# A change to a kernel

A Trainium2 kernel in raw Bass. Each change is traced through the code before it is run; then its result is given, and at the end why.

## The inputs

From the reference program:

~~~python
D_MODEL = 1024
BATCH = 1
SEQ = 256
DEPTH = 1
GRID_W = 64
CTX_LEN = 256
RET_HEADS = 8
RET_QK_DIM = 128
RET_V_DIM = 256
RET_QK = RET_HEADS * RET_QK_DIM
RET_V = RET_HEADS * RET_V_DIM
RET_CHUNK = 128
ROPE_BASE = 10000.0
CONV_DIM = D_MODEL
CONV_WIDTH = 31
N_BRANCHES = 2
N_GROUPS = 4
EXPERTS_PER_GROUP = 8
N_EXPERTS = N_GROUPS * EXPERTS_PER_GROUP
EXPERT_TOP_K = 2
EXPERT_FF = 512
LN_EPS = 1e-5
ALPHA = (2.0 * DEPTH) ** 0.25
BETA = (8.0 * DEPTH) ** -0.25
Q_OFF = 0
K_OFF = Q_OFF + RET_QK
V_OFF = K_OFF + RET_QK
G_OFF = V_OFF + RET_V
GLU_OFF = G_OFF + RET_V
GATE_OFF = GLU_OFF + 2 * CONV_DIM
IN_COLS = GATE_OFF + N_BRANCHES * D_MODEL
EPS = 1e-6
CHUNK = 128
GM_GROUPS = 8
GM_GROUP_DIM = 64
GM_WIDTH = GM_GROUPS * GM_GROUP_DIM
WINDOW = 128
Q_HEADS = 8
KV_HEADS = 2
Q_PER_KV = Q_HEADS // KV_HEADS
HEAD_DIM = 64
ATTN_WIDTH = Q_HEADS * HEAD_DIM
KV_WIDTH = KV_HEADS * HEAD_DIM
REL_BUCKETS = 32
REL_MAX_EXACT = REL_BUCKETS // 2
REL_MAX_DIST = 128
TOP_K = 2
def setup_inputs(seed=0):
    out = dict(first_inputs(seed))
    for name, value in second_inputs(seed + 1).items():
        if name != "x":
            out[name + "_2"] = value
    return out
def setup_inputs(seed=0):
    import zlib
    import numpy as np
    out = dict(_drawn_inputs(seed))
    spreads = {}
    factors = {'b_ada': 6.688,
     'b_in': 5.553,
     'conv_dw_b': 8.0,
     'conv_ln_g': 26.888,
     'conv_ln_b': 50.034,
     'b_conv_out': 39.945,
     'b_mix_out': 13.141,
     'b_router_grp': 23.813,
     'b_router_exp': 27.188,
     'ln2_b': 2.965,
     'attn_norm_g_2': 3.647,
     'gm_v_norm_g_2': 31.41,
     'gm_b_spatial_2': 20.75,
     'attn_sinks_2': 34.176,
     'router_group_b_2': 26.672,
     'router_expert_b_2': 31.264,
     'ln1_b': 3.247,
     'ffn_norm_g_2': 8.0,
     'router_group_w_2': 3.119,
     'router_expert_w_2': 3.538,
     'expert_w_gate_2': 2.738}
    for name, (base, spread) in spreads.items():
        noise = np.random.default_rng([zlib.crc32(name.encode()), seed]).standard_normal(out[name].shape)
        drawn = base * np.exp(spread * noise) if base else spread * noise
        out[name] = __import__('jax').numpy.asarray(drawn.astype(out[name].dtype))
    for name, factor in factors.items():
        out[name] = (out[name] * factor).astype(out[name].dtype)
    return out
~~~

## The kernel

This version passes the check below. Parts that the changes do not touch are left out, as marked.

~~~python
from contextlib import ExitStack
import numpy as np
import concourse.bass as bass
from concourse import mybir
F32 = mybir.dt.float32
ALU = mybir.AluOpType
ACT = mybir.ActivationFunctionType
AX = mybir.AxisListType
P = 128
D = 1024
L = 256
DT = D // P
LT = L // P
# ... lines 14 to 67 left out
CCOLS, NC = columns(("ident", 128), ("ones", 128), ("pick", 9), ("cos", 256), ("sin", 256), ("dpos", 512),
# ... lines 69 to 117 left out
        before = [v for v in range(w) if loads[v]["bay"] == x["bay"]]
# ... lines 119 to 122 left out
def build(nc, a):
    jobs, J, loads, last_of = make_jobs()
    first_of_moe = [J[f"moe{n}", 0, 0] for n in range(2)]
    with ExitStack() as ctx:
# ... lines 127 to 136 left out
        uT = sb("uT", [P, DT, L])
# ... lines 138 to 157 left out
        pick, b_ada = lead[:, DT * 2:DT * 2 + 2], lead[:, DT * 2 + 2:DT * 2 + 50]
        lgs = sb("lgs", [P, 6, 16])
        wctx = sb("wctx", [P, LT, 2, 8])
        mv = sb("mv", [P, LT, HEADS, 2])
        rstd = sb("rstd", [P, LT * HEADS])
        bst = sb("bst", [P, LT, 18])
        rs = sb("rs", [P, L])
        rt = biasr[:, :, :].rearrange("p a n -> p (a n)")
        def flat(t):
            return t[:, :, :].rearrange("p a n -> p (a n)")
        bays = [ring[:, i, :] for i in range(RING)] + [flat(RA), flat(Vc), flat(KQ), ZC[:, 0:BLK]]
        SPLIT = 7 * 512
        bays.append((extra[:, :], flat(uT)[:, 0:BLK - SPLIT], SPLIT))
        SPARE_SPLIT = 2560
        bays.append((flat(small)[:, DT * (512 + SLOTS):], flat(V)[:, SPARE_SPLIT:], SPARE_SPLIT))
        def weights(W, at, n):
            if isinstance(W, tuple):
                return W[0][:, at:at + n] if at < W[2] else W[1][:, at - W[2]:at - W[2] + n]
            return W[:, at:at + n]
        def W_of(j):
            return bays[loads[j["w"]]["bay"]]
        WIDE = 512 + SLOTS
        xsc = small[:, :, :].rearrange("p a n -> p (a n)")[:, 0:DT * WIDE].rearrange("p (k n) -> p k n", k=DT)
        dead = const[:, CCOLS["cos"]:CCOLS["cos"] + 2560]
        xs = dead[:, 0:512].rearrange("p (k n) -> p k n", k=DT)
        Ek = dead[:, 512:1024].rearrange("p (q n) -> p q n", q=4)
        G = dead[:, 1024:2048].rearrange("p (c t n) -> p c t n", c=4, t=LT)
        hid = dead[:, 2048:2304]
        hts = dead[:, 2304:2560].rearrange("p (c m) -> p c m", c=2)
        mw = flat(V)
        ys, S = mw[:, 0:512], mw[:, 512:768]
        Sk = mw[:, 768:1280].rearrange("p (k n) -> p k n", k=2)
        placer = mw[:, 1280:1792].rearrange("p (k n) -> p k n", k=2)
        weightr = mw[:, 1792:2304].rearrange("p (k n) -> p k n", k=2)
        diag = mw[:, 1280:2304].rearrange("p (v q n) -> p v q n", v=2, q=4)
        sg = mw[:, 2304:2560]
        slotcol, slotcol_n = wctx[:, 0, 0, 0:1], wctx[:, 0, 0, 1:2]
        xs_n = dead[:, 512:768].rearrange("p (k n) -> p k n", k=DT)
        ys_n, S_n = dead[:, 768:1024], dead[:, 1024:1280]
        sg_n, hid_n, hts_n = dead[:, 1280:1408], dead[:, 1408:1536], dead[:, 1536:1664]
        order_of = mw[:, 768:937].rearrange("p (s e) -> p s e", s=13)
        order_by = mw[:, 1024:1193].rearrange("p (s e) -> p s e", s=13)
        lgT = mw[:, 768:1024]
        uTf = flat(uT)
# ... lines 202 to 207 stand in the diff
        final_row = uTf[:, 1024:2048]
        hot, rel = flat(Kc)[0:32, 0:384], flat(Kc)[0:32, 384:384 + QH]
        outside = extra[0:QH, 3072:3456]
        relb = outside
        pT = ZC[:, 0:2 * QH * P]
        gu, aT, bT = conv[:, 0:4, :], conv[:, 4:8, :], Eqd
        q2, k2, v2 = RA[:, 0:4, :], RA[:, 4, :], RA[:, 5, :]
        ws = S0f.rearrange("p (g t) -> p g t", g=8)
        idle = flat(V)[:, 0:2 * P]
        warm = table[:, P - 1:P]
        tab = table[:, :].bitcast(mybir.dt.int32)
        ctxT, ucT = RA[:, 0:DT], RA[:, DT:2 * DT]
        Kct = flat(Kc).rearrange("p (a n) -> p a n", a=LT)
        Vct = flat(Vc).rearrange("p (a n) -> p a n", a=LT)
        Vt = flat(V).rearrange("p (a n) -> p a n", a=LT)
        On = flat(RA).rearrange("p (a n) -> p a n", a=LT)
        adaR = rawf.rearrange("p (a n) -> p a n", a=2)
        swapped = Ph
        u_sums = [kw, Pc] + [extra[:, D * i:D * (i + 1)].rearrange("p (a n) -> p a n", a=4) for i in range(3)]
        w_sums = [ring[:, SUM_BAY, D * i:D * (i + 1)].rearrange("p (a n) -> p a n", a=4) for i in range(4)] + [raw]
        k_sums = [home[:, 4 * i:4 * i + 4, :] for home in (V, Vc) for i in range(4)]
        retT, gT, mT, SQ = Vc, V, kT, qT
        yT = kT
        raw2 = rawf.rearrange("p (a n) -> p a n", a=LT)
        PP = [ctx.enter_context(nc.psum_tensor(f"PP{i}", [P, 4, L], F32)) for i in range(2)]
        MB = [ctx.enter_context(nc.psum_tensor(f"MB{i}", [P, 2, L], F32)) for i in range(4)]
        held = J["mix", 0, 0]["pair"]
        assert held == J["out2", 0, 0]["pair"]
        bank = [flat(PP[(held + i // 2) % 2])[:, 512 * (i % 2):512 * (i % 2 + 1)] for i in range(4)]
        gate_n, y_n, up_n, turned_n = bank[0][:, L:L + P], bank[3][:, 0:L], bank[3][:, L:L + P], bank[3][:, L + P:2 * L]
        spread = (bank[3], flat(MB[2]))
        acc = [[flat(MB[2 * t + g]) for g in range(2)] for t in range(LT)]
        yt_pair = 1 - J["u2", 0, 0]["pair"]
        def yt_at(k):
            return PP[yt_pair][:, k, :] if k < 4 else MB[(k - 4) // 2][:, k % 2, :]
        rank_at = bank[2][:, 0:96]
        def row_part(t, part):
            if part == 2:
                return bank[t][:, P:2 * P]
            return flat(MB[2 * t + part])[:, 0:(4 - part) * P]
        PARTS_AT = (0, 512, 896, 1024)
        PPt = [p[:, :, :].rearrange("p a n -> p (a n)").rearrange("p (a n) -> p a n", a=LT) for p in PP]
        relb_d = nc.dram_tensor("relb_d", [QH, P, 384], F32, kind="Internal")
        RT, end = columns(("lt", 72), ("cr", 36), ("nc", 36), ("gd", 8), ("e2", 2), ("gm", 2), ("gw", 2), ("cm", 2), ("eq", 8), ("c", 8),
                        ("top", 16), ("idx", 4), ("i8", 16), ("w1", 2), ("w2", 2), ("tmp", 64), ("mean", 4), ("rd", 2), ("nm", 2),
                        ("A", 128), ("M", 64), ("zero", 32), ("cnt", 32), ("inc", 32), ("off", 32), ("val", 64), ("prod", 128),
                        ("pos", 4), ("ovf", 32), ("xinc", 32), ("xfirst", 32), ("adj", 32), ("t1", 32), ("ex", 8), ("win", 8),
                        ("posp", 4), ("mx", 8), ("sk", 8), ("den", 8))
# ... lines 256 to 261 left out
        def r_(name):
            return rt[:, RT[name]:RT[name] + widths[name]]
# ... lines 264 to 269 left out
        ident, ones = cst("ident", P), cst("ones", P)
# ... lines 271 to 273 left out
        job_done = sem("job_done")
        pair_free = [sem("pair_free0"), sem("pair_free1")]
        dve_own, act_own = sem("dve_own"), sem("act_own")
# ... lines 277 to 304 left out
        n2 = {k: sem(f"n2_{k}") for k in ("centre", "rows_a", "rows_v", "turned", "y_a", "y_v", "sq_a", "sq_v", "sum_ps",
                                          "rooted", "u_scaled", "u2_scaled", "res", "gate_ps", "gate_kept")}
# ... lines 307 to 377 left out
            def link(self, ins):
                self.n += 1
                ins.then_inc(self.sem, 1)
                self.eng.wait_ge(self.sem, self.n)
# ... lines 382 to 390 left out
        def _(sp):
# ... lines 392 to 459 left out
            for n in FIRST_MOE0:
# ... lines 461 to 463 left out
                elif loads[w]["bay"] == 5:
                    sp.wait_ge(ret_turned, 6)
                elif loads[w]["bay"] == 6:
                    job_wait(sp, J["cout", 1, 0])
                elif loads[w]["bay"] == 7:
                    sp.wait_ge(b2["relb_dram"], 16)
                    sp.wait_ge(sums_ps, 1)
                elif loads[w]["bay"] == SPARE:
# ... lines 472 to 478 left out
            for w in range(at[2], at[3]):
# ... lines 480 to 482 left out
                elif bay == 3:
                    sp.wait_ge(b2["b_ps"], 2)
                elif bay == 6:
                    job_wait(sp, J["pa", 0, 1])
                elif bay == 5:
                    job_wait(sp, J["out2", 1, 0])
                elif bay == SPARE:
# ... lines 490 to 492 left out
            for q, (done, nth) in enumerate((("rows", 1), ("rows", 2), ("rows", 3))):
                sp.wait_ge(fin[done], nth)
                sp.dma_start(a["out"][q // 2, :, (q % 2) * 512:(q % 2 + 1) * 512], Kct[:, q // 2, (q % 2) * 512:(q % 2 + 1) * 512]
# ... lines 496 to 498 left out
        def _(pool):
# ... lines 500 to 521 left out
            pool.wait_ge(n2["centre"], 1)
# ... lines 523 to 529 left out
            last = Kct[:, 1, 512:1024]
            say(pool, nc.gpsimd.tensor_tensor(last, last, final_row[:, 512:1024], ALU.mult), fin["scaled"], 2)
        @block.scalar
        def _(act):
# ... lines 534 to 656 left out
            def route_and_experts(n):
# ... lines 658 to 660 left out
                nc.scalar.activation(r_("rd"), r_("rd"), ACT.Sqrt, bias=cst("eps", 2)[:, n:n + 1]).then_inc(m["root_out"], 1)
                act.wait_ge(m["rs_ready"], n + 1)
                for part in (2, 0, 1):
                    for t in range(LT):
                        rows = Kct[:, t, PARTS_AT[part]:PARTS_AT[part + 1]]
                        if n == 0:
                            ins = nc.scalar.activation(rows, row_part(t, part), ACT.Identity, scale=r_("rd")[:, t:t + 1],
                                                       bias=r_("nm")[:, t:t + 1])
                        else:
                            ins = nc.scalar.activation(rows, row_part(t, part), ACT.Copy, scale=r_("rd")[:, t:t + 1])
# ... lines 671 to 674 left out
                if n == 0:
                    act.wait_ge(n2["gate_ps"], 1)
                    nc.scalar.activation(gate_row, bank[3], ACT.Copy, scale=float(D)).then_inc(n2["gate_kept"], 1)
# ... lines 678 to 688 left out
                def keep_first(half, expert):
# ... lines 690 to 697 left out
                    elif half == 1:
# ... lines 699 to 736 left out
                for k in range(E - 1):
# ... lines 738 to 762 left out
                    for nth, (w, kind, _) in enumerate(steps[k + 1] if k + 2 < E else [(WINDOWS[n], "M", 0)]):
                        place = 32 + k + 1 if nth else k + 1
                        at = act.value_load(tab[0:1, place:place + 1], min_val=0, max_val=512)
                        if nth == 0:
                            if n == 0 and k in (1, 3, 5, 7):
                                act.wait_ge(m["x_kept"], k + 3)
                            elif n == 1 and k < 2:
# ... lines 770 to 789 left out
            def rows_root(n):
                nc.scalar.activation(warm, cst("eps", 1), ACT.Sqrt)
                act.wait_ge(moe[n]["var_in"], 2 * n + 2)
                nc.scalar.activation(r_("rd"), r_("rd"), ACT.Sqrt, bias=cst("eps", 2)[:, n:n + 1]).then_inc(moe[n]["root_out"], 1)
            route_and_experts(0)
            rows_root(0)
            act.wait_ge(n2["centre"], 1)
            for g in range(2):
                nc.scalar.activation(Kct[:, 0, g * 512:(g + 1) * 512], acc[0][g], ACT.Identity, scale=r_("rd")[:, 0:1],
                                     bias=r_("nm")[:, 0:1]).then_inc(n2["rows_a"], 1)
            for b in (0, 2):
                act.wait_ge(n2["turned"], b + 1)
                for k in (2 * b, 2 * b + 1):
                    ins = nc.scalar.activation(yT[:, k, :], yt_at(k), ACT.Identity, scale=fold[:, 5, k:k + 1], bias=fold[:, 6, k:k + 1])
                ins.then_inc(n2["y_a"], 1)
# ... lines 805 to 808 left out
            for b in (0, 2):
                nc.scalar.activation(SQ[:, 2 * b:2 * b + 2, :], hT[:, 2 * b:2 * b + 2, :], ACT.Square).then_inc(n2["sq_a"], 1)
            act.wait_ge(n2["sum_ps"], 1)
            nc.scalar.activation(rs[:, :], MB[3][:, 0, :], ACT.Sqrt, bias=cst("eps", 2)[:, 1:2]).then_inc(n2["rooted"], 1)
# ... lines 813 to 816 left out
            act.wait_ge(n2["u2_scaled"], 1)
# ... lines 818 to 842 left out
            nc.scalar.activation(Kct[:, 1, 512:1024], acc[1][1], ACT.Copy, scale=r_("rd")[:, 1:2]).then_inc(fin["scaled"], 1)
            act.wait_ge(fin["scaled"], 2)
            act.dma_start(a["out"][1, :, 512:1024], Kct[:, 1, 512:1024]).then_inc(out_done, 16)
        @block.tensor
        def _(pe):
            def job(j, tiles=None, between=None, at_half=None):
# ... lines 849 to 858 left out
                elif kind in ("cm8", "cm8c", "cm4"):
# ... lines 860 to 874 left out
                elif kind in ("tm8", "tm8c"):
# ... lines 876 to 883 left out
                elif kind == "kv":
# ... lines 885 to 990 left out
            def token_products(i):
                parts = range(2) if i >= R7 else range(1)
                for p in range(7):
# ... lines 994 to 997 left out
                    elif n >= 7 * G7 + 4:
# ... lines 999 to 1053 left out
            def turn_ret(b):
# ... lines 1055 to 1057 left out
                for i in range(4):
                    for t in range(LT):
                        ins = pe.transpose(MB[2 * (b % 2) + i // 2][:, i % 2, t * P:(t + 1) * P],
                                           On[:, t, b * 512 + i * P:b * 512 + (i + 1) * P], ident)
# ... lines 1062 to 1066 left out
            def keep_clock(n, spare):
                for _ in range(n):
                    pe.matmul(spare[:, 0:P], ident, ones, start=True, stop=True)
# ... lines 1070 to 1078 left out
            def turn_mixed(half):
                pe.wait_ge(mix_in, half + 1)
                for k in range(4 * half, 4 * half + 4):
                    for t in range(LT):
                        ins = pe.transpose(MB[k // 2][:, k % 2, t * P:(t + 1) * P], m_rows[:, t, k * P:(k + 1) * P], ident)
# ... lines 1084 to 1087 left out
            def last_projection(n, src):
# ... lines 1089 to 1103 left out
                def turn(k):
                    for t in range(LT):
                        at = row_part(t, 2) if k == 7 else row_part(t, k // 4)[:, (k % 4) * P:(k % 4 + 1) * P]
                        ins = pe.transpose(at, hT[:, k, t * P:(t + 1) * P], ident)
# ... lines 1108 to 1114 left out
                def between(nth):
# ... lines 1116 to 1123 left out
                    elif nth == 1:
# ... lines 1125 to 1127 left out
                    elif nth == 2:
                        pe.wait_ge(m["tile_in"], 8 * n + 6)
                        turn(6)
                    elif nth == 4:
                        pe.wait_ge(m["tile_in"], 8 * n + 7)
                        turn(5)
                        route_tiles(5, 7)
                    else:
                        pe.wait_ge(m["tile_in"], 8 * n + 8)
                        route_tiles(7, 8)
                        turn(7)
                job(j, tiles=m["tile_ps"], between=between)
                if n == 0:
                    for k in range(DT):
                        g = k // 4
                        ins = pe.matmul(bank[3][SLOTS * g:SLOTS * (g + 1), (k % 4) * P:(k % 4 + 1) * P], ones[:, 0:SLOTS],
                                        gate_diag[:, k, :], start=True, stop=True, tile_position=(0, SLOTS * g))
                    ins.then_inc(n2["gate_ps"], 1)
            def route_and_experts(n):
                m, E = moe[n], EXPERTS[n]
                keep_clock(ROUTE_WAIT, bank[2][:, P:2 * P])
                pe.wait_ge(m["hot_ready"], n + 1)
                M, tri = r_("M"), cst("tri", P)
                pe.matmul(rank_at[:, 0:E], tri, M[:, 0:E], start=True, stop=True)
                pe.matmul(rank_at[:, E:2 * E], tri, M[:, E:2 * E], start=True, stop=False)
                pe.matmul(rank_at[:, E:2 * E], ones, M[:, 0:E], start=False, stop=True)
                for t in range(LT):
                    ins = pe.matmul(rank_at[:, 2 * E:3 * E], ones, M[:, t * E:(t + 1) * E], start=t == 0, stop=t == 1)
                ins.then_inc(m["ranks"], 1)
                def gather(c, half, out):
                    for k in range(4 * half, 4 * half + 4):
                        for t in range(LT):
                            ins = pe.matmul(out[:, (k % 4) * P:(k % 4 + 1) * P], Kct[:, t, k * P:(k + 1) * P], G[:, c % 4, t, :],
                                            start=t == 0, stop=t == 1)
                    ins.then_inc(m["gathered"], 1)
                def scatter(t, done=None, first=False):
                    for g in range(2):
                        rows = slice(SLOTS * g, SLOTS * (g + 1))
                        ins = pe.matmul(acc[t][g], S[rows, t * P:(t + 1) * P], ys[rows, :], start=first, stop=done == "acc_done",
                                        tile_position=(SLOTS * g, 0))
                        if done is not None:
                            ins.then_inc(m[done], 1)
                def scatter_n(part, before):
                    if before:
                        pe.wait_ge(m["scattered"], before)
                    for t, g in ((part, 0), (part, 2), (1 - part, 1), (1 - part, 3)):
                        rows = slice(NARROW * g, NARROW * (g + 1))
                        pe.matmul(acc[t][g // 2][:, (g % 2) * L:(g % 2 + 1) * L], S_n[rows, t * P:(t + 1) * P], ys_n[rows, :],
                                        start=False, stop=False, tile_position=(NARROW * g, 0)).then_inc(m["scattered"], 1)
                def residual(k):
# ... lines 1178 to 1183 stand in the diff
                            pe.wait_ge(m["x_kept"], UNITS_BEFORE[n] + early + k // 4)
                        for g in range(2):
                            ins = pe.matmul(bank[q][SLOTS * g:SLOTS * (g + 1), 0:L], x[:, k, :],
                                            weights(W, k * 512 + g * 256, 256), start=k == 0,
                                            stop=k == DT - 1, tile_position=(0, SLOTS * g))
                    return ins
                def gate_or_up_n(out, W):
                    for k in range(DT):
                        for g in range(4):
                            ins = pe.matmul(out[NARROW * g:NARROW * (g + 1), :], xs_n[:, k, :], weights(W, k * 512 + g * P, P),
                                            start=k == 0, stop=k == DT - 1, tile_position=(0, NARROW * g))
                    return ins
                def turn_hidden_n(k):
                    pe.wait_ge(m["hid_ready"], k + 1)
                    pe.transpose(turned_n, hid_n, ident).then_inc(m["ht_ps"], 1)
                def down_n(k, W):
                    pe.wait_ge(m["ht_ready"], k + 1)
                    for c in range(4):
                        for g in range(4):
                            ins = pe.matmul(y_n[NARROW * g:NARROW * (g + 1), :], hts_n[:, NARROW * c:NARROW * (c + 1)],
                                            weights(W, c * D + g * L, L), start=c == 0, stop=c == 3, tile_position=(0, NARROW * g))
                    return ins
                def turn_hidden(k):
                    pe.wait_ge(m["hid_ready"], k + 1)
                    for c in range(2):
                        ins = pe.transpose(bank[1][:, L + c * P:L + (c + 1) * P], hid[:, c * P:(c + 1) * P], ident)
                    ins.then_inc(m["ht_ps"], 1)
                def down(k, W):
                    pe.wait_ge(m["ht_ready"], k + 1)
                    for c in range(4):
                        for g in range(2):
                            ins = pe.matmul(bank[2][SLOTS * g:SLOTS * (g + 1), :],
                                            hts[:, c % 2, SLOTS * (c // 2):SLOTS * (c // 2 + 1)],
                                            weights(W, c * D + g * 512, 512), start=c == 0, stop=c == 3,
                                            tile_position=(0, SLOTS * g))
                    return ins
                pe.wait_ge(m["u_rows"], n + 1)
                keep_clock(RANK_WAIT, flat(MB[3]))
                if n == 0:
                    pe.wait_ge(n2["gate_kept"], 1)
                pe.wait_ge(m["g_ready"], CHUNKS_BEFORE[n] + 1)
                for half in range(2):
                    gather(0, half, spread[half])
                def gather_more(units):
# ... lines 1228 to 1259 left out
                        else:
                            turn_hidden_n(w)
                for k in range(E - 1):
                    jg, ju, jd = (J[f"moe{n}", 3 * k + q, 0] for q in range(3))
                    if k:
                        pe.wait_ge(m["xs_ready"], steps[k][-1][0])
                    w_wait(pe, jg["w"])
                    for _, kind, _ in steps[k]:
                        if kind == "M":
                            ins = gate_or_up(0, W_of(jg), xs if k else x_first, None if k else 1)
                        else:
                            ins = gate_or_up_n(gate_n, W_of(jg))
                    ins.then_inc(job_done, 1)
                    if k == 1:
                        pe.wait_ge(m["diag_ready"], n + 1)
                        pe.wait_ge(m["x_kept"], UNITS_BEFORE[n] + (6 if n else 4))
                        for v in range(2):
                            ins = pe.matmul(spread[v], ones, diag[:, v].rearrange("p q n -> p (q n)"), start=True, stop=True)
                        if n == 0:
                            ins = pe.matmul(flat(MB[3]), ones, stat_diag.rearrange("p q n -> p (q n)"), start=True, stop=True)
                        ins.then_inc(m["bc_ps"], 1)
                    w_wait(pe, ju["w"])
                    for _, kind, _ in steps[k]:
                        if kind == "M":
                            ins = gate_or_up(1, W_of(ju), xs if k else x_first)
                        else:
                            pe.wait_ge(m["y_kept"], steps[k - 1][-1][0] + 2)
                            ins = gate_or_up_n(up_n, W_of(ju))
                    ins.then_inc(job_done, 1)
                    if k == 0 and n == 0:
                        gather_more((2,))
                        turn_hidden(k)
                        gather_more((3,))
                    elif k == 0:
                        gather_more((2, 3))
                        turn_hidden(k)
                        gather_more((4, 5))
                    else:
                        if k == 1:
                            pe.wait_ge(m["bc_kept"], 2 + n)
                            if n == 1:
                                gather_more((6,))
                        scatter_step(steps[k - 1], 0)
                        turn_step(steps[k])
# ... lines 1304 to 1314 stand in the diff
                    for w, kind, _ in steps[k]:
                        if kind == "M":
                            ins = down(w, W_of(jd))
                        else:
                            ins = down_n(w, W_of(jd))
                    ins.then_inc(job_done, 1)
                wg, wu, wd = (bays[x] for x in tail_bays(n))
                def up_halves(W, arrived):
                    for k in range(DT):
                        if k % 4 == 0:
                            pe.wait_ge(m["wu_rest" if k else "wu_full"], arrived)
                        for g in range(2):
                            ins = pe.matmul(bank[1][SLOTS * g:SLOTS * (g + 1), 0:L], xs[:, k, :],
                                            weights(W, k * 512 + g * 256, 256), start=k == 0,
                                            stop=k == DT - 1, tile_position=(0, SLOTS * g))
                    return ins
                def down_half(half, W):
                    for c in range(4):
                        for g in range(2):
                            ins = pe.matmul(bank[2 + half][SLOTS * g:SLOTS * (g + 1), 0:L],
                                            hts[:, c % 2, SLOTS * (c // 2):SLOTS * (c // 2 + 1)],
                                            weights(W, c * D + g * 512 + half * L, L), start=c == 0, stop=c == 3,
                                            tile_position=(0, SLOTS * g))
                    return ins
                T = pe.value_load(tab[0:1, 64:65], min_val=1, max_val=9)
                with pe.Fori(0, T) as i:
                    k = i + WINDOWS[n]
                    pe.wait_ge(m["xs_ready"], k)
                    pe.wait_ge(m["wg_full"], i * 16 + 16)
                    gate_or_up(0, wg, xs).then_inc(m["gate_done"], 1)
                    up_halves(wu, i * 16 + 16).then_inc(m["up_done"], 1)
                    pe.wait_ge(m["y_kept"], i * 2 + (WINDOWS[n] + 1))
                    pe.wait_ge(m["s_ready"], k)
                    scatter(0)
                    turn_hidden(k)
                    scatter(1, "scattered")
                    pe.wait_ge(m["ht_ready"], k + 1)
                    pe.wait_ge(m["wd_full"], i * 16 + 16)
                    down_half(0, wd).then_inc(m["down_done"], 1)
                    pe.wait_ge(m["wd_rest"], i * 16 + 16)
                    down_half(1, wd).then_inc(m["down_done"], 1)
                pe.wait_ge(m["s_ready"], T + WINDOWS[n])
                for half in range(2):
                    pe.wait_ge(m["y_kept"], T * 2 + (WINDOWS[n] + half))
                    for t in range(LT):
                        for g in range(2):
                            rows = slice(SLOTS * g, SLOTS * (g + 1))
                            ins = pe.matmul(acc[t][g][:, half * L:(half + 1) * L], S[rows, t * P:(t + 1) * P],
# ... lines 1363 to 1368 left out
            for k in range(DT):
                if k % 4 == 0:
                    pe.wait_ge(n2["rows_a"], k // 4 + 1)
                    pe.wait_ge(n2["rows_v"], k // 4 + 1)
                for t in range(LT):
                    ins = pe.transpose(yt_at(k)[:, t * P:(t + 1) * P], Kct[:, t, k * P:(k + 1) * P], ident)
                if k % 2:
                    ins.then_inc(n2["turned"], 1)
            def square_mean():
                pe.wait_ge(n2["sq_v"], 1)
                pe.matmul(MB[3][:, 0, :], ones, SQ[:, 2, :], start=True, stop=True).then_inc(n2["sum_ps"], 1)
            def half_turned(b):
                pe.wait_ge(n2["y_a"], b)
                pe.wait_ge(n2["y_v"], b)
            w_wait(pe, J["u2", 0, 0]["w"])
            deep_job(J["u2", 0, 0], yT, {0: lambda: half_turned(1), 4: lambda: half_turned(2), 5: square_mean})
            pe.wait_ge(n2["u_scaled"], 2)
# ... lines 1386 to 1408 left out
            def attn_turn(qb):
                pe.wait_ge(b2["p_ready"], qb + 1)
                i = 0
                for h in range(QH):
                    for kb in range(0 if qb else 1, 2):
                        ins = pe.transpose(flat(MB[i // 4])[:, (i % 4) * P:(i % 4 + 1) * P], Kc[:, h, kb * P:(kb + 1) * P], ident)
# ... lines 1415 to 1444 left out
        def _(dve):
# ... lines 1446 to 1494 left out
            link(V_.reciprocal(lgs[:, 2, :], lgs[:, 2, :]))
# ... lines 1496 to 1535 left out
            def rope(r):
                dst = (qT, kT)[r // 2][:, 4 * (r % 2):4 * (r % 2) + 4, :]
                of = raw if r < 2 else dst
                cos4, sin4 = (cst(n, L).unsqueeze(1).to_broadcast([P, 4, L]) for n in ("cos", "sin"))
# ... lines 1540 to 1543 left out
            def with_bias(j, n, dst):
                job_wait(dve, j)
                dve.wait_ge(bias_full[n % 2], 16 * (n // 2 + 1))
                evac(j, V_.tensor_tensor(dst, PPt[j["pair"]], biasr[:, n % 2, :].unsqueeze(1).to_broadcast([P, LT, 512]), ALU.add))
# ... lines 1548 to 1575 left out
            def add_product(i, p):
# ... lines 1577 to 1579 left out
                if src == "k":
                    at = lambda half: slice(4 * b + 2 * half, 4 * b + 2 * half + 2)
                    lat, ctx = [kT[:, at(half), :] for half in range(2)], [Kc[:, at(half), :] for half in range(2)]
                    bias = [vec[:, VCOLS["b_k"] + 4 * b + 2 * half:VCOLS["b_k"] + 4 * b + 2 * half + 2].unsqueeze(2).to_broadcast([P, LT, L])
                            for half in range(2)]
                else:
                    at = lambda half: slice(512 * b + 256 * half, 512 * b + 256 * (half + 1))
                    lat, ctx = [Vt[:, :, at(half)] for half in range(2)], [Vct[:, :, at(half)] for half in range(2)]
                    bias = [biasr[:, b % 2, 256 * half:256 * (half + 1)].unsqueeze(1).to_broadcast([P, LT, 256]) for half in range(2)]
# ... lines 1589 to 1664 left out
            link(V_.reciprocal(rstd[:, :], rstd[:, :]))
# ... lines 1666 to 1671 left out
            def add_token_product(i, p):
# ... lines 1673 to 1684 left out
                elif p == 2:
                    link(V_.tensor_copy(o22, M) if src == "ret" else V_.tensor_tensor(o22, M, bias_step, ALU.add))
                    ins = V_.tensor_tensor(o12, o21, o22, ALU.add)
                elif p == 3:
# ... lines 1689 to 1702 left out
            for b in range(4):
                for p in range(7):
# ... lines 1705 to 1707 left out
                    elif 2 <= p < 6:
# ... lines 1709 to 1712 left out
            for b in range(4):
                for p in range(7):
# ... lines 1715 to 1717 left out
                    elif b == 0 and p in (0, 1):
# ... lines 1719 to 1729 left out
            def centre():
                ln_wait(dve, "mean", 1)
                for half in range(2):
                    h = slice(4 * half, 4 * half + 4)
                    V_.tensor_tensor(conv[:, h, :], conv[:, h, :], MB[0][:, 0:1, :].to_broadcast([P, 4, L]), ALU.subtract
# ... lines 1735 to 1738 left out
            def divide():
                ln_wait(dve, "rooted", 1)
                ln_wait(dve, "centred", 2)
                link(V_.reciprocal(rs[:, :], rs[:, :]))
                for half in range(2):
                    h = slice(4 * half, 4 * half + 4)
                    ln_say(dve, V_.tensor_tensor(conv[:, h, :], conv[:, h, :], rs[:, :].unsqueeze(1).to_broadcast([P, 4, L]),
# ... lines 1746 to 1750 left out
            for p in range(7):
# ... lines 1752 to 1757 left out
                elif p < 5:
# ... lines 1759 to 1771 left out
            for b in range(2):
# ... lines 1773 to 1775 left out
                evac(j, V_.tensor_tensor(raw2, PPt[j["pair"]], biasr[:, b, :].unsqueeze(1).to_broadcast([P, LT, 512]), ALU.add))
# ... lines 1777 to 1780 left out
            def fold_router(n):
                m, cols = moe[n], GROUPS + EXPERTS[n]
                per_d = lambda x: x.unsqueeze(2).to_broadcast([P, DT, cols])
# ... lines 1784 to 1788 left out
                V_.tensor_tensor(gate_diag, ident.unsqueeze(1).to_broadcast([P, DT, P]),
                                 modT[:, 0, 40:48].unsqueeze(2).to_broadcast([P, DT, P]), ALU.mult)
# ... lines 1791 to 1839 left out
            def route(n):
# ... lines 1841 to 1847 left out
                if n == 0:
                    say(dve, V_.tensor_copy(r_("rd"), mean[:, :, 1]), m["var_in"], 2 * n + 1)
                else:
                    link(V_.tensor_tensor(r_("rd"), mean[:, :, 0], mean[:, :, 0], ALU.mult))
                    say(dve, V_.tensor_tensor(r_("rd"), r_("rd"), mean[:, :, 1], ALU.add), m["var_in"], 2 * n + 1)
# ... lines 1853 to 1860 left out
                link(V_.reciprocal(r_("rd"), r_("rd")))
                for t in range(LT):
                    ins = V_.scalar_tensor_tensor(lt[:, t, :], raw_at[:, 2 * t, 0:cols] if n else lt[:, t, :], r_("rd")[:, t:t + 1],
                                                  rowc("rb1", cols) if n else r_("cr"), ALU.mult, ALU.add)
                if n == 0:
                    V_.scalar_tensor_tensor(r_("nm"), mean[:, :, 0], -1.0, r_("rd"), ALU.mult, ALU.mult).then_inc(m["rs_ready"], 1)
# ... lines 1867 to 1872 left out
                over_g = lambda x: r_(x).unsqueeze(2).to_broadcast([P, LT, GROUPS])
                link(V_.tensor_reduce(r_("gm"), lg4, AX.X, ALU.max))
                link(V_.tensor_tensor(eq, lg4, over_g("gm"), ALU.is_equal))
                link(V_.scalar_tensor_tensor(c, eq, -64.0, cst("slot", GROUPS).unsqueeze(1).to_broadcast([P, LT, GROUPS]), ALU.mult, ALU.add))
# ... lines 1877 to 1879 left out
                link(V_.scalar_tensor_tensor(tmp.rearrange("p t (g n) -> p t g n", g=GROUPS), eq.unsqueeze(3).to_broadcast([P, LT, GROUPS, EG]),
# ... lines 1881 to 1892 left out
                link(V_.tensor_tensor(r_("A")[:, 0:4 * E].rearrange("p (q n) -> p q n", q=4), iota[:, 0:E].unsqueeze(1).to_broadcast([P, 4, E]),
                                      r_("idx").unsqueeze(2).to_broadcast([P, 4, E]), ALU.is_equal))
# ... lines 1895 to 1904 left out
                both = lambda x: x.unsqueeze(1).to_broadcast([P, LT, E])
# ... lines 1906 to 1915 left out
                def of_tokens(out):
                    link(V_.tensor_tensor(prod, A, val.unsqueeze(1).to_broadcast([P, 2, LT, E]), ALU.mult))
                    link(V_.tensor_reduce(out, prod.rearrange("p k t n -> p (k t) n"), AX.X, ALU.add))
                of_tokens(r_("pos"))
                def assigned_rows(c):
# ... lines 1921 to 1924 left out
                    link(V_.tensor_tensor(Ek, iota.unsqueeze(1).to_broadcast([P, 4, P]),
                                          r_("pos").unsqueeze(2).to_broadcast([P, 4, P]), ALU.is_equal))
                    V_.tensor_tensor(G[:, c % 4], Ek[:, 0:2], Ek[:, 2:4], ALU.add).then_inc(m["g_ready"], 1)
                R = E - FIXED
                along = lambda x: x.unsqueeze(1).to_broadcast([P, R, R])
                across = lambda x: x.unsqueeze(2).to_broadcast([P, R, R])
# ... lines 1931 to 1985 left out
                over_e = lambda x: x.unsqueeze(1).to_broadcast([P, J8, E])
                over_j = lambda x: x.unsqueeze(2).to_broadcast([P, J8, E])
# ... lines 1988 to 1997 left out
                link(V_.tensor_scalar(r_("win"), r_("win"), 512.0, None, ALU.min))
                if n == 0:
                    V_.tensor_copy(tab[0:1, 0:E], e_("off")[0:1])
                    V_.tensor_copy(tab[0:1, 72:73], iota[0:1, E - 1:E])
                    V_.tensor_copy(tab[0:1, 96:97], e_("off")[0:1, E - 1:E])
                else:
                    V_.tensor_copy(tab[0:1, 0:E], o_("offs")[0:1])
                    V_.tensor_copy(tab[0:1, 96:97], o_("offs")[0:1, E - 1:E])
                    V_.tensor_scalar(tab[0:1, 32:32 + 8], o_("offs")[0:1, 0:8], float(SLOTS), 512.0, ALU.add, ALU.min)
                V_.tensor_copy(tab[0:1, 73:81], r_("ex")[0:1])
                V_.tensor_copy(tab[0:1, 97:105], r_("win")[0:1])
                say(dve, V_.tensor_scalar(tab[0:1, 64:65], e_("xinc")[0:1, E - 1:E], 1.0, None, ALU.add), m["items_ready"], 2 * n + 1)
                dve.wait_ge(m["exp_out"], n + 1)
                link(V_.tensor_reduce(r_("gw"), t2("gd", GROUPS), AX.X, ALU.add))
                link(V_.scalar_tensor_tensor(r_("w1"), r_("e2"), 1.0, r_("gw"), ALU.add, ALU.mult))
                link(V_.reciprocal(r_("w1"), r_("w1")))
                link(V_.tensor_tensor(r_("w2"), r_("w1"), r_("e2"), ALU.mult))
                if n == 0:
                    link(V_.tensor_tensor(e_("adj"), e_("xfirst"), iota[:, 0:E], ALU.subtract))
                    link(V_.tensor_scalar(e_("adj"), e_("adj"), float(SLOTS), float(SLOTS * (E - 1)), ALU.mult, ALU.add))
                    link(V_.tensor_scalar(e_("t1"), iota[:, 0:E], float(SLOTS), None, ALU.mult))
                    link(V_.scalar_tensor_tensor(val, rank, float(D), both(e_("t1")), ALU.mult, ALU.add))
                    link(V_.scalar_tensor_tensor(t2("tmp", E), rank, SLOTS / D, both(e_("adj")), ALU.is_ge, ALU.mult))
                else:
                    link(V_.tensor_tensor(e_("t1"), o_("base"), o_("cap"), ALU.add))
                    link(V_.scalar_tensor_tensor(e_("adj"), e_("xfirst"), float(SLOTS), e_("t1"), ALU.mult, ALU.subtract))
                    link(V_.tensor_scalar(e_("adj"), e_("adj"), float(SLOTS * (WINDOWS[n] + 1)), None, ALU.add))
                    link(V_.scalar_tensor_tensor(val, rank, float(D), both(o_("base")), ALU.mult, ALU.add))
                    link(V_.tensor_tensor(t2("tmp", E), val, both(e_("t1")), ALU.is_ge))
                    link(V_.tensor_tensor(t2("tmp", E), t2("tmp", E), both(e_("adj")), ALU.mult))
                link(V_.tensor_tensor(val, val, t2("tmp", E), ALU.add))
                def linked(ins, k, step):
                    ins.then_inc(m["step"], 1)
                    stepped[0] += 1
                    dve.wait_ge(m["step"], k * 3 + step if k is not None else stepped[0])
                stepped = [0]
                def hidden(k, looped=None):
                    linked(V_.tensor_scalar(slotcol, slotcol, float(SLOTS), None, ALU.add), looped, 1)
                    dve.wait_ge(m["sg_ready"], k + 1)
                    V_.tensor_tensor(hid, bank[1][:, 0:L], sg, ALU.mult).then_inc(m["hid_ready"], 1)
                job_wait(dve, J[f"moe{n}", 1, 0])
                hidden(0)
                of_tokens(r_("posp"))
                if n == 0:
# ... lines 2042 to 2047 stand in the diff
                ins.then_inc(m["diag_ready"], 1)
                def step_hidden(w, kind, since):
                    at = slotcol if kind == "M" else slotcol_n
                    if kind == "N" and since == w:
                        since += 1
                    linked(V_.tensor_scalar(at, at, float(SLOTS * since), None, ALU.add), None, 1)
                    dve.wait_ge(m["sg_ready"], w + 1)
                    if kind == "M":
                        ins = V_.tensor_tensor(hid, bank[1][:, 0:L], sg, ALU.mult)
                    else:
                        ins = V_.tensor_tensor(hid_n, up_n, sg_n, ALU.mult)
                    ins.then_inc(m["hid_ready"], 1)
                if n == 0:
                    for c in range(2, CHUNKS[0]):
                        assigned_rows(c)
                def residual(t):
                    link(V_.tensor_tensor(hT[:, t, :], hT[:, t, :], stat_rows[:, 0, :], ALU.mult))
                    link(V_.tensor_tensor(hT[:, t, :], hT[:, t, :], stat_rows[:, 1, :], ALU.add))
                    say(dve, V_.tensor_scalar(hT[:, t, :], hT[:, t, :], fold[:, 2, t:t + 1], fold[:, 3, t:t + 1], ALU.mult, ALU.add),
                        n2["res"], t + 1)
                def placing(looped=None):
                    for c in range(2):
                        linked(V_.scalar_tensor_tensor(Sk[:, c], placer[:, c], slotcol, weightr[:, c], ALU.is_equal, ALU.mult),
                               looped, c + 2)
                    V_.tensor_tensor(S, Sk[:, 0], Sk[:, 1], ALU.add).then_inc(m["s_ready"], 1)
                def placing_n(w):
                    dve.wait_ge(m["s_ready"], w)
                    for c in range(2):
                        linked(V_.scalar_tensor_tensor(Sk[:, c], placer[:, c], slotcol_n, weightr[:, c], ALU.is_equal, ALU.mult),
                               None, c + 2)
                    V_.tensor_tensor(S_n, Sk[:, 0], Sk[:, 1], ALU.add).then_inc(m["s_ready"], 1)
                def keep_y():
                    if n == 0:
                        ins = V_.tensor_tensor(ys, bank[2], gate_row, ALU.mult)
                    else:
                        ins = V_.tensor_copy(ys, bank[2])
                    ins.then_inc(m["y_kept"], 1)
                def keep_y_half(half):
                    cols = slice(half * L, (half + 1) * L)
                    if n == 0:
                        ins = V_.tensor_tensor(ys[:, cols], bank[2 + half][:, 0:L], gate_row[:, cols], ALU.mult)
                    else:
                        ins = V_.tensor_copy(ys[:, cols], bank[2 + half][:, 0:L])
# ... lines 2091 to 2094 left out
                for k in range(E - 1):
# ... lines 2096 to 2106 left out
                    if n == 0 and k == 0:
                        dve.wait_ge(n2["gate_kept"], 1)
# ... lines 2109 to 2116 left out
                    elif n == 0 and 2 <= k < 10:
# ... lines 2118 to 2129 left out
                for t in range(LT):
                    for g in range(2):
                        dve.wait_ge(m["acc_done"], 4 * n + 2 * t + g + 1)
                        ins = V_.bn_stats(bst[:, t, 6 * g:6 * g + 6], acc[t][g])
# ... lines 2134 to 2137 left out
                if n == 0:
                    say(dve, V_.tensor_copy(r_("rd"), mean[:, :, 1]), m["var_in"], 2 * n + 2)
                else:
                    link(V_.tensor_tensor(r_("rd"), mean[:, :, 0], mean[:, :, 0], ALU.mult))
                    say(dve, V_.tensor_tensor(r_("rd"), r_("rd"), mean[:, :, 1], ALU.add), m["var_in"], 2 * n + 2)
                dve.wait_ge(m["root_out"], 2 * n + 2)
                if n == 0:
                    link(V_.reciprocal(r_("rd"), r_("rd")))
                    V_.scalar_tensor_tensor(r_("nm"), mean[:, :, 0], -1.0, r_("rd"), ALU.mult, ALU.mult).then_inc(n2["centre"], 1)
                    for g in range(2):
                        V_.tensor_scalar(Kct[:, 1, g * 512:(g + 1) * 512], acc[1][g], mean[:, 1, 0:1], r_("rd")[:, 1:2],
                                         ALU.subtract, ALU.mult).then_inc(n2["rows_v"], 1)
                else:
                    say(dve, V_.reciprocal(r_("rd"), r_("rd")), fin["divided"], 1)
                    dve.wait_ge(b2["ld"], 16 * 13)
                    for t, g in ((0, 0), (0, 1), (1, 0)):
                        V_.scalar_tensor_tensor(Kct[:, t, g * 512:(g + 1) * 512], acc[t][g], r_("rd")[:, t:t + 1],
                                                final_row[:, g * 512:(g + 1) * 512], ALU.mult, ALU.mult).then_inc(fin["rows"], 1)
            route(0)
            for b in (1, 3):
                dve.wait_ge(n2["turned"], b + 1)
                for k in (2 * b, 2 * b + 1):
                    ins = V_.tensor_scalar(yT[:, k, :], yt_at(k), fold[:, 5, k:k + 1], fold[:, 6, k:k + 1], ALU.mult, ALU.add)
                ins.then_inc(n2["y_v"], 1)
# ... lines 2162 to 2170 left out
            for i, b in enumerate((0, 2)):
                dve.wait_ge(n2["sq_a"], i + 1)
                link(V_.tensor_tensor(SQ[:, 2:4, :], SQ[:, 2:4, :], SQ[:, 2 * b:2 * b + 2, :], ALU.add))
            V_.tensor_tensor(SQ[:, 2, :], SQ[:, 2, :], SQ[:, 3, :], ALU.add).then_inc(n2["sq_v"], 1)
            dve.wait_ge(n2["rooted"], 1)
            link(V_.reciprocal(rs[:, :], rs[:, :]))
            rs4 = rs[:, :].unsqueeze(1).to_broadcast([P, 4, L])
            dve.wait_ge(n2["y_a"], 2)
            dve.wait_ge(n2["y_v"], 2)
            for half in range(2):
                h = slice(4 * half, 4 * half + 4)
                V_.tensor_tensor(uT[:, h, :], yT[:, h, :], rs4, ALU.mult).then_inc(n2["u_scaled"], 1)
# ... lines 2183 to 2185 left out
            ins.then_inc(n2["u2_scaled"], 1)
            dve.wait_ge(n2["u2_scaled"], 1)
            dve.sem_inc(pair_free[j["pair"]], 1)
            dve.wait_ge(b2["ld"], 16 * 12)
            say(dve, V_.tensor_tensor(ws, ws, cst("causal", P).unsqueeze(1).to_broadcast([P, 8, P]), ALU.mult), b2["ws_ready"], 1)
# ... lines 2191 to 2200 left out
            link(V_.reciprocal(rs[:, 0:2], rs[:, 0:2]))
# ... lines 2202 to 2204 left out
            say(dve, V_.tensor_tensor(raw2, raw2, rowc("gm_g", 512).unsqueeze(1).to_broadcast([P, LT, 512]), ALU.mult),
                b2["v_ready"], 1)
            dve.wait_ge(b2["sp_ps"], 1)
            for q in range(2):
                bias = flat(Ph)[:, 0:512].rearrange("p (a t) -> p a t", a=4)[:, 2 * q:2 * q + 2, :]
                ins = V_.tensor_tensor(aT[:, 2 * q:2 * q + 2, :].rearrange("p a (c t) -> p a c t", c=2),
                                       MB[q][:, :, :].rearrange("p a (c t) -> p a c t", c=2),
                                       bias.unsqueeze(2).to_broadcast([P, 2, LT, P]), ALU.add)
# ... lines 2213 to 2215 left out
            for qb in range(2):
# ... lines 2217 to 2226 left out
                link(V_.tensor_reduce(r_("mx"), sc, AX.X, ALU.max))
                link(V_.tensor_tensor(r_("mx"), r_("mx"), rowc("sinks", QH), ALU.max))
                V_.tensor_tensor(r_("sk"), rowc("sinks", QH), r_("mx"), ALU.subtract)
                say(dve, V_.tensor_tensor(sc, sc, r_("mx").unsqueeze(2).to_broadcast([P, QH, L - w0]), ALU.subtract),
# ... lines 2231 to 2234 left out
                link(V_.reciprocal(r_("den"), r_("den")))
                say(dve, V_.tensor_tensor(sc, sc, r_("den").unsqueeze(2).to_broadcast([P, QH, L - w0]), ALU.mult),
# ... lines 2237 to 2266 left out
def constants():
# ... lines 2268 to 2273 left out
    put("ident", np.eye(P))
# ... lines 2275 to 2367 left out
~~~

## The check

Each version is built for the chip and then run in the instruction-level simulator with its race detector on. The run must end, and the outputs must be finite and agree with the reference within bounds. A version can fail by a data race, a semaphore race, a deadlock, NaN or inf, wrong values, a read of memory that it has not written, or a refusal by the build. The simulator fills memory that was never written with NaN and refuses most reads of bytes that still belong to an earlier tile. The race detector takes semaphore waits and drains, with what follows from them, as order. Queue order serves between TensorE's matmuls and transposes, except in the row-tile case below; on another engine it does not order a compute instruction's write after an earlier compute instruction's read, whatever the distance. It also counts as data races, when nothing orders them, two engines on one PSUM bank and 32-partition quadrant, reads included; two matmuls from different row tiles of one tiling mode into one bank and quadrant; and two Pool instructions in which different Q7 cores both read or both write the same 16 partitions, the cores being counted from each operand's start partition. A wait on an engine's compute instruction covers its earlier compute instructions. Most reads of SBUF or PSUM bytes last written under another tensor's name are refused, padding included.

## Change 1, to the kernel above

~~~diff
--- before.py
+++ after.py
@@ -202,6 +202,7 @@
         wb = uTf[:, 0:288].rearrange("p (k c) -> p k c", k=DT)
         wsum = uTf[:, 512:584]
         stat_diag = uTf[:, 1024:1536].rearrange("p (q n) -> p q n", q=4)
+        spread_of_rows = uTf[:, 512:768].rearrange("p (t n) -> p t n", t=LT)
         stat_rows = uTf[:, 1536:2048].rearrange("p (v n) -> p v n", v=2)
         gate_diag = uTf[:, 1024:2048].rearrange("p (k n) -> p k n", k=DT)
         gate_row = uTf[:, 512:1024]
@@ -1178,6 +1179,8 @@
                     for t in range(LT):
                         pe.matmul(acc[t][k // 4][:, (k % 4) * P:(k % 4 + 1) * P], hT[:, k, t * P:(t + 1) * P], ident,
                                   start=False, stop=False)
+                def residual_rows(t, g):
+                    pe.matmul(acc[t][g], spread_of_rows[:, t, :], Kct[:, t, g * 512:(g + 1) * 512], start=False, stop=False)
                 def gate_or_up(q, W, x, early=None):
                     for k in range(DT):
                         if early is not None and k % 4 == 0:
@@ -1304,11 +1307,12 @@
                         scatter_step(steps[k - 1], 1)
                         if n == 0 and k in UNIT_AT:
                             gather_more((UNIT_AT[k],))
-                        adds = k - (8, 4)[n]
-                        if 0 <= adds < DT:
-                            if n == 0:
-                                pe.wait_ge(n2["res"], adds + 1)
+                        adds = k - (8, 3)[n]
+                        if n == 0 and 0 <= adds < DT:
+                            pe.wait_ge(n2["res"], adds + 1)
                             residual(adds)
+                        elif n == 1 and 0 <= adds < 2 * LT:
+                            residual_rows(adds // 2, adds % 2)
                         if k == 1 and n == 1:
                             gather_more((7,))
                     w_wait(pe, jd["w"])
@@ -2042,6 +2046,10 @@
                     dve.wait_ge(n2["gate_ps"], 1)
                     V_.tensor_tensor(stat_diag, ident.unsqueeze(1).to_broadcast([P, 4, P]),
                                      rt[:, RT["rd"]:RT["rd"] + 4].unsqueeze(2).to_broadcast([P, 4, P]), ALU.mult)
+                else:
+                    link(V_.reciprocal(r_("mx")[:, 0:LT], r_("rd")))
+                    V_.tensor_tensor(spread_of_rows, ident.unsqueeze(1).to_broadcast([P, LT, P]),
+                                     r_("mx")[:, 0:LT].unsqueeze(2).to_broadcast([P, LT, P]), ALU.mult)
                 for v, x in ((0, r_("posp")), (1, rt[:, RT["w1"]:RT["w1"] + 4])):
                     ins = V_.tensor_tensor(diag[:, v], ident.unsqueeze(1).to_broadcast([P, 4, P]),
                                            x.unsqueeze(2).to_broadcast([P, 4, P]), ALU.mult)
~~~

### Trace

1. The diff, hunk by hunk.
 - Hunk 1 names `spread_of_rows`, columns 512..767 of `uTf` (tensor `uT`), as [P, 2, 128].
 - Hunk 2 adds `residual_rows(t, g)`: one matmul into `acc[t][g]` with `spread_of_rows[:, t, :]` stationary and 512 columns of `Kct` moving.
 - Hunk 3 keeps the `n == 0` residual (from k = 8, with its wait on `n2["res"]`). For `n == 1` it replaces eight `residual(adds)` calls from k = 4 with four `residual_rows` calls from k = 3.
 - Hunk 4 adds two DVE instructions for `n == 1` before `diag`: a linked reciprocal of `rd` into `mx[0:2]`, and `ident * mx` into `spread_of_rows`.

2. Hunk 1: does another live buffer own columns 512..767 of `uT`? The printed aliases are `wb` 0..287, `wsum` 512..583, `stat_diag` 1024..1535, `stat_rows` 1536..2047, `gate_diag` and `final_row` 1024..2047, and `gate_row` 512..1023. A weight block spans 4096 columns (`c * D + g * 512 + 512` at c = 3, g = 1). The bay made of `extra` and `uT` has SPLIT = 3584, so it takes 4096 - 3584 = 512 columns, 0..511. It ends exactly where the new name begins. `final_row` starts at 1024. Only `wsum` and `gate_row` overlap, besides `uT` used whole.

3. Are those overlapping users finished? `gate_row` is read in `keep_y` and `keep_y_half` only under `n == 0`. Whole `uT` is written by DVE ("u_scaled") as input to the second block's projections. `wsum` belongs to the router fold, whose body is left out; a router sum is consumed before routing. The new write follows `job_wait(dve, J[f"moe{n}", 1, 0])`, the up product at k = 0. A wait on an engine's compute instruction covers its earlier compute instructions, so every earlier PE read of `uT` is finished. The earlier DVE accesses are followed by many linked waits. No printed DMA or Pool line touches 512..767 here.

4. Hunk 4: is `mx` free, and does `rd` hold the right value? Adding the `RT` widths in order puts `mx` at 984..991 of the 1024 columns in `rt`, with an end of 1008, so it fits. Its users are the attention maxima, in `for qb in range(2)`, ended by linked reciprocals and `say` calls before routing. The helper `o_` is defined in left-out lines and could share columns. Its printed uses (`offs`, `base`, `cap`) all precede the new write, and `mx` is consumed by the very next instruction.

5. `rd` was made by `link(V_.reciprocal(r_("rd"), r_("rd")))` in `route(1)`. The next printed write of it is the tail's `say(...)` after `acc_done`. The slice is [P, 2], as is `r_("rd")`. The reciprocal is linked, so the multiply reads a finished `mx`. This matters because the Trainium skill's VectorE page says the drain does not make a same-engine read-after-write safe. The multiply has [P, 2, 128] shapes throughout and fp32 in SBUF; both inputs start at partition 0, so the quadrant rule on two SBUF inputs is met.

6. Does PE see a finished `spread_of_rows`? The write is not linked, but the following `diag` loop ends in `ins.then_inc(m["diag_ready"], 1)` on the same engine, and a wait on it covers earlier instructions. PE runs `pe.wait_ge(m["diag_ready"], n + 1)` at k = 1, value 2 for n = 1. The first `residual_rows` is at k = 3. The read is ordered, and the bytes were written under `uT`.

7. Hunk 3, trips for n = 1. At k = 1, 2, adds is -2, -1: nothing. k = 3 gives adds 0, (t, g) = (0, 0); k = 4 gives (0, 1); k = 5 gives (1, 0); k = 6 gives (1, 1); k = 7 gives adds 4, refused by `adds < 2 * LT`. Every accumulator bank is served once. Is E large enough? The old code needed k = 11 for adds = 7, so k = 6 exists. For n = 0, adds = k - 8 with the same bounds and wait, so nothing changes.

8. Values: what does `Kct` hold for n = 1? ACT writes `rows = row_part(t, part) * rd` with `ACT.Copy`, and `row_part` holds the transposes of `hT` from `turn(k)`. With parts at 0, 512, 896, 1024 all eight k are covered. So `Kct[t] = h * rd`, with rd per token, which is the partition of `Kct`. The matmul gives `diag(1/rd).T @ Kct`, entry (p, n) = Kct[p, n] / rd[p] = h[p, n]. This equals the old `hT.T @ ident` to fp32 rounding. Any inaccuracy of the Sqrt table cancels, since the same `rd` is inverted. Lines 671 to 674 are left out; the printed lines show no other scaling of `Kct`.

9. Is `Kct` intact at k = 3..6? PE waits `m["u_rows"]` before its first gather, and gathers go on reading `Kct`. The next printed writes are the final rows, which follow `acc_done`, after all these PE reads. The old residual's `hT` read is gone, which adds no hazard.

10. PSUM: is the accumulation open when `start=False` is used? `acc[t][g]` is bank MB[2t+g]. `spread[1]` uses MB[2] up to k = 1, where PE waits `m["bc_kept"]` before scattering. The scatter of `steps[0]`, at k = 1, starts the banks, though the body of `scatter_step` is left out; k = 3 comes two steps later. The Trainium skill's PSUM page says a matmul without `first_mm` adds where the bit is set, and a 512-column, 128-partition output is exactly one bank. No second start on these banks is printed later, so the added rows are not overwritten.

11. Row tiles: could the new matmul collide with `scatter_n`, whose row tiles are 32 high? The new one contracts over all 128 rows, so it is not a row tile of that mode, and the check counts only tiles of one mode. The `scattered` counts are untouched, since `residual_rows` increments nothing. DVE reads these banks only after `acc_done`. No engine conflict opens.

12. Weighing. The riskiest new access is PE's read of `spread_of_rows` in recycled `uT` columns. It closes on the `moe1` up-job wait before the write and the `diag_ready` wait before the read. The algebra restores h, and the four trips cover four banks. What remains is in left-out lines: a hidden user of these columns or a hidden scale on `Kct`. The forecast is a pass.

Verdict before the run: it passes the check (chance of passing: 87 in 100).

### Result

The version passed the check. It also gave the right result on a Trainium2 chip.

## Why change 1 passed

A near version failed with a data race:

~~~text
RaceCondition: Single-core race (core 0)
WRITE(uT) without proper synchronization with prior op WRITE(uT) that updates b2_ld to 208, but this WRITE only waited on b2_ld >= 192. The prior op is SDMA packets on SWDGE queue 0 (qPoolDynamic) engines 0,1,2,3,4,5,6,7,8,9,10,11,12,13,14,15 (#34 on engine 0).
Prior Instruction I-1039 :  PL DMACopy wait:S[job_done]>=141 out=[dt.float32@uT_set+1024:[[2048, 128], [1, 1024]]] in=[dt.float32@in_final_row_set:[[0, 128], [1, 1024]]] queue=qPoolDynamic mode=Copy oob_is_err=True cce_op=AluOpType.bypass single_packet=False ant_dge_precooked=False  update:S[b2_ld]+=16
[cut]
~~~

From that version to this one:

~~~diff
--- before.py
+++ after.py
@@ -203,5 +203,5 @@
         wsum = uTf[:, 512:584]
         stat_diag = uTf[:, 1024:1536].rearrange("p (q n) -> p q n", q=4)
-        spread_of_rows = stat_diag[:, 0:LT, :]
+        spread_of_rows = uTf[:, 512:768].rearrange("p (t n) -> p t n", t=LT)
         stat_rows = uTf[:, 1536:2048].rearrange("p (v n) -> p v n", v=2)
         gate_diag = uTf[:, 1024:2048].rearrange("p (k n) -> p k n", k=DT)
~~~

The easiest place to break was which recycled columns of `uT` hold `spread_of_rows`. `final_row = uTf[:, 1024:2048]` shares that tensor. The near version put the new matrix at `stat_diag[:, 0:LT, :]`, columns 1024..1279. Its message names the prior write: a Pool DMACopy into `uT_set+1024`, 1024 columns from `in_final_row_set`, which takes `b2_ld` to 208 = 16 * 13.

The later write had waited only for 192. That fits `dve.wait_ge(b2["ld"], 16 * 12)`; DVE's printed wait for `16 * 13` stands only in the tail, before `final_row` is read. The message as cut does not show the later instruction, but the one line that differs moves a single write, the multiply into `spread_of_rows`. At that point the load could still be landing, so either write could spoil the other.

The line that keeps this version right is `spread_of_rows = uTf[:, 512:768]`: it ends 256 columns below the DMA's first, so no wait on that load is needed. The deciding rule, from the check, is that a DMA's write and a compute engine's write to the same bytes need an order that semaphore waits or drains give.

The write itself follows `job_wait(dve, J[f"moe{n}", 1, 0])`, and PE reads it only after `pe.wait_ge(m["diag_ready"], n + 1)`. The values hold because `Kct` is `h * rd` and the matrix is `diag(1/rd)`.

The trace in hindsight. Step 2 decided it by the range: the new name ends at 767 and `final_row` starts at 1024. The trace did not mention that `final_row` is filled by a DMA that may still be in flight, which is the danger the near version showed.

Step 5 is false where it says "The next printed write of it is the tail's `say(...)`": the first is `link(V_.tensor_tensor(r_("rd"), mean[:, :, 0], mean[:, :, 0], ALU.mult))`, also after `acc_done`, so its conclusion stands.

Step 3 guessed at the `wsum` consumer, and steps 4, 8 and 10 leaned on left-out lines (`o_`, other scaling of `Kct`, `scatter_step`). The pass settles these doubts for this run, and the chip's right result agrees with it.

To carry over. When a change places a new buffer in recycled columns of a tensor, compare its column range with every alias of that tensor, including one that a DMA fills early for a later phase.
